# A change to a kernel

A Trainium2 kernel in raw Bass. Each change is traced through the code before it is run; then its result is given, and at the end why.

## The inputs

From the reference program:

~~~python
D_MODEL = 1024
BATCH = 1
SEQ = 256
DEPTH = 2
DEC_BATCH = 8
DEC_SEQ = 4
PAST_LEN = 2048
PAGE_SIZE = 128
N_A_LAYERS = DEPTH // 2
N_B_LAYERS = DEPTH - N_A_LAYERS
N_DENSE = (DEPTH + 1) // 2
N_MOE = DEPTH // 2
CONV_WIDTH = 31
N_HEADS = 16
HEAD_DIM = 64
N_KV_HEADS = 4
GROUP = N_HEADS // N_KV_HEADS
BLOCK = 64
TOP_N = 16
WINDOW = 512
CMP_HIDDEN = 2 * HEAD_DIM
FORCE_SCORE = 1e4
Q_BLOCK = 32
N_BUCKETS = 32
MAX_EXACT = N_BUCKETS // 2
MAX_DISTANCE = 128
D_FF = 2816
N_EXPERTS = 8
TOP_K_EXPERTS = 2
D_FF_EXPERT = 2816
KV_SLOTS = 6
PAGED_SLOTS = 4
EPS = 1e-6
NEG = -1e30
TINY = 1e-30
kernel_name = "yoco_conformer_conv_nsa_decoder_step"
~~~

The reference program's inputs, by name, type and shape:

~~~text
x_prompt: float32 [1, 256, 1024]
x_sample: float32 [8, 4, 1024]
cache_kv: float32 [160, 128, 4, 4, 64]
state_win_kv: float32 [8, 512, 2, 4, 64]
state_conv: float32 [1, 8, 30, 1024]
page_table: int32 [8, 16]
norm_mix: float32 [2, 1024]
norm_ffn: float32 [2, 1024]
norm_kv: float32 [1024]
norm_final: float32 [1024]
conv_w_pw1: float32 [1, 1024, 2048]
conv_b_pw1: float32 [1, 2048]
conv_w_dw: float32 [1, 31, 1024]
conv_b_dw: float32 [1, 1024]
conv_ln_g: float32 [1, 1024]
conv_ln_b: float32 [1, 1024]
conv_w_pw2: float32 [1, 1024, 1024]
conv_b_pw2: float32 [1, 1024]
w_kv: float32 [1024, 1536]
cmp_pos: float32 [2, 64, 64]
cmp_w1: float32 [2, 4096, 128]
cmp_w2: float32 [2, 128, 64]
nsa_w_in: float32 [1, 1024, 1072]
nsa_w_out: float32 [1, 1024, 1024]
rel_bias: float32 [32, 16]
ffn_w_gate: float32 [1, 1024, 2816]
ffn_w_up: float32 [1, 1024, 2816]
ffn_w_down: float32 [1, 2816, 1024]
moe_w_router: float32 [1, 1024, 8]
moe_w_gate: float32 [1, 8, 1024, 2816]
moe_w_up: float32 [1, 8, 1024, 2816]
moe_w_down: float32 [1, 8, 2816, 1024]
~~~

## The kernel

This version passes the check below. Parts that the changes do not touch are left out, as marked.

~~~python
import math
from contextlib import ExitStack
import numpy as np
import concourse.bass as bass
from concourse import mybir
F32 = mybir.dt.float32
I32 = mybir.dt.int32
ALU = mybir.AluOpType
ACT = mybir.ActivationFunctionType
AXX = mybir.AxisListType.X
P = 128
D = 1024
# ... lines 13 to 19 left out
NH, HD, NKV, G = 16, 64, 4, 4
KVC = NKV * HD
# ... lines 22 to 24 left out
NFREE = NBLK - 2
NBK = 32
DFF, FC = 2816, 22
NE = 8
GC = 3 * NH
EPS, NEG, TINY, FORCE = 1e-6, -1e30, 1e-30, 1e4
PAIRS = NB // 2
RING = 5
# ... lines 33 to 40 stand in the diff
    nf = np.maximum(n, 1).astype(np.float32)
    large = 16 + (np.log(nf / 16) / math.log(128 / 16) * 16).astype(np.int32)
    return np.where(n < 16, n, np.minimum(large, NBK - 1))
def constants():
    c = {}
    c["ident"] = np.eye(P)
    c["flip"] = np.eye(P)[::-1]
    y = np.arange(TOE)
    oh = np.zeros((NBK + 1, TOE))
# ... lines 50 to 53 left out
    q = np.arange(TP)
    ohc = np.zeros((NBK, 2, 4, P))
    mc = np.zeros((P, 2, 4))
    for qt in range(2):
        for n in range(4):
            d = q[qt * P:(qt + 1) * P] - (n * BLOCK + BLOCK - 1)
            ohc[bucket(d), qt, n, np.arange(P)] = 1
# ... lines 61 to 63 left out
    r = np.arange(P)
    rb, rh, rt = r // 64, (r // 4) % 16, r % 4
    def onehot(pos):
        m = np.zeros((4, NBK, len(pos)))
        for t in range(4):
            m[t, bucket(PAST + t - pos), np.arange(len(pos))] += 1
            m[t, NBK - 1] -= 1
        return m.reshape(P, -1)
    c["oh_smp"] = np.concatenate([onehot(np.arange(PAST - WIN, PAST)),
                                  onehot(PAST + np.arange(TSN) % TS),
                                  onehot(np.arange(NBLK) * BLOCK + BLOCK - 1)], 1)
    c["last_bucket"] = (np.arange(P) % NBK == NBK - 1).astype(float)[:, None]
    c["own_token"] = (np.arange(P)[:, None] // NBK == np.arange(4)[None]).astype(float)
    kb, kt = np.arange(TSN) // TS, np.arange(TSN) % TS
    mn = np.zeros((P, PAIRS, TSN))
    sel = np.zeros((TSN, PAIRS, P))
    for pr in range(PAIRS):
        mn[:, pr] = np.where((kb[None] == 2 * pr + rb[:, None]) & (kt[None] <= rt[:, None]), 0, NEG)
# ... lines 82 to 84 left out
    c["mask_win"] = np.where(np.arange(4)[None] >= rt[:, None], 0, NEG)
    c["row_head"] = (rh[:, None] == np.arange(16)[None]).astype(float)
    c["row_half"] = (rh[:, None] // 4 % 2 == np.arange(2)[None]).astype(float)
    c["same_kv"] = ((r[:, None] // 16 == r[None] // 16) & (rt[:, None] == rt[None])).astype(float)
    i = np.arange(NFREE)
    c["earlier"] = np.broadcast_to((i[None] < i[:, None]).reshape(1, -1), (P, NFREE * NFREE))
# ... lines 91 to 96 stand in the diff
def build(nc, a, out):
    ctx = ExitStack()
    with ctx:
        sem_names = {}
        def sem(name):
            if name not in sem_names:
                sem_names[name] = ctx.enter_context(nc.semaphore(name))
            return sem_names[name]
        base0 = ctx.enter_context(nc.sbuf_tensor("arena", [P, ARENA // 4], F32))
        cursor = [0]
        def view(off, *shape, parts=P):
            n = int(np.prod(shape))
# ... lines 109 to 115 left out
        def take(*shape, parts=P):
            off = cursor[0]
            cursor[0] += int(np.prod(shape))
            return view(off, *shape, parts=parts)
# ... lines 120 to 194 left out
        edge = take(NFREE)
# ... lines 196 to 200 left out
        biasc = take(2, 4, NH)
        wr = take(KD, NE)
        before = take(P)
# ... lines 204 to 209 stand in the diff
        ohtoe = take(TOE, parts=NBK + 1)
        rel33 = take(NH, parts=NBK + 1)
        ohcp = take(8, P, parts=NBK)
# ... lines 213 to 278 left out
        Ye = take(D)
# ... lines 280 to 297 left out
        rkB = take(3, NE, NE)
        HT = He.rearrange("p a b -> p (a b)")
        key8 = take(NE)
        rank8 = take(NE)
        place = take(2, NE)
        cap8 = take(NE)
        room8 = take(NE)
        sort8 = take(NE, NE)
# ... lines 306 to 314 left out
        Hs = sqflat[:, 0:8 * P].rearrange("p (a c) -> p a c", a=2)
        es = sqflat[:, 8 * P:16 * P].rearrange("p (a c) -> p a c", a=2)
# ... lines 317 to 322 left out
        zero = view(top_l0, D)
# ... lines 324 to 326 left out
        ps = ctx.enter_context(nc.psum_tensor("ps", [P, 8, 512], F32))
        xg_dram = nc.dram_tensor("xg_scratch", [(3 * NE + 2) * P, D], F32, kind="Internal").ap()
        yg_dram = nc.dram_tensor("yg_scratch", [3 * NE * P, D], F32, kind="Internal").ap()
# ... lines 330 to 334 left out
        def cols(w, c0, slot, n=256):
# ... lines 336 to 340 left out
        for j in range(4):
            for half in range(2):
                plan.append(lambda s, c=half * D + j * 256: cols(a["conv_w_pw1"][0], c, s))
        for u in range(11):
            for w in ("ffn_w_gate", "ffn_w_up"):
                plan.append(lambda s, w=w, c=u * 256: cols(a[w][0], c, s))
        for k in range(11):
            plan.append(rows2(a["ffn_w_down"][0], k))
        for j in range(6):
            plan.append(lambda s, c=j * 256: cols(a["w_kv"], c, s))
        def win_slot(s, pr, gg):
            w = a["nsa_w_in"][0]
            v = s.rearrange("p (k g q d) -> p k g q d", k=KD, g=2, q=2)
            return [(v[:, :, g2, q, :], w[:, c0:c0 + HD].rearrange("(k p) n -> p k n", p=P))
                    for q in range(2) for g2 in range(2)
                    for c0 in [512 * pr + 256 * q + HD * (2 * gg + g2)]]
        for pr in range(2):
            for gg in range(2):
                plan.append(lambda s, pr=pr, gg=gg: win_slot(s, pr, gg))
        def wout_slot(s, c0):
            w = a["nsa_w_out"][0][:, c0:c0 + 256].rearrange("(p q g d) n -> p q d g n", p=2, q=2, g=4)
            v = s.rearrange("x (p g n) -> x p g n", p=2, g=4)
            return [(v[64 * q:64 * q + 64, pr], w[pr, q]) for pr in range(2) for q in range(2)]
        for j in range(4):
            plan.append(lambda s, c=j * 256: wout_slot(s, c))
        NPRE = len(plan)
        full = [sem(f"ring_full{s}") for s in range(RING)]
        counts, need = [0] * RING, []
        for g, f in enumerate(plan):
            s = g % RING
            counts[s] += 16 * len(f(ring[:, s, :]))
            need.append((s, counts[s]))
        mfull = [(full[s], counts[s]) for s in range(RING)] + [(sem(f"kv_in{u}"), (PAIRS - 1) * (64 if u < 8 else 32))
                                                              for u in range(0, 10, 2)] + [(sem("kv_first0"), 4 * 64 + 32)]
        M0 = -(-NPRE // RING) * RING
# ... lines 376 to 383 stand in the diff
            def __call__(self, ins):
                self.n += 1
# ... lines 386 to 405 left out
        def kv_unit(eng, page, pr, u):
# ... lines 407 to 412 left out
            elif pr == 1 and u < 5:
                eng.wait_ge(sem("prompt_done"), 1)
            elif pr == 1:
# ... lines 416 to 432 left out
        def _(sp):
            def weights(g0, g1):
                for g in range(g0, g1):
                    if g >= RING:
                        sp.wait_ge(slot_used, g - RING + 1)
# ... lines 438 to 443 left out
            sp.dma_start(pagesI, a["page_table"].rearrange("b n -> (b n)").unsqueeze(0)).then_inc(sem("pt_in"), 16)
# ... lines 445 to 453 left out
            sp.wait_ge(slot_used, 8)
# ... lines 455 to 469 left out
            sp.wait_ge(sem("y_put"), YZERO)
# ... lines 471 to 479 left out
            def expert_slot(e, turn, k):
                slot = mslots[k % MRING]
                if k < 22:
                    w = a["moe_w_up" if k % 2 else "moe_w_gate"][0]
                    c0 = (k // 2) * 256
# ... lines 485 to 491 left out
            def expert_slots(e, turn, k0=0):
                for k in range(k0, 33):
                    last = k - MRING
                    sp.wait_ge(slot_used, turn * EPAD + (M0 + (4 * (last // 4) + 4 if 0 <= last < 20 else last + 1)))
                    expert_slot(e, turn, k)
            def experts(j, turn):
                e = sp.value_load(orderI[0:1, bass.ds(j, 1)], min_val=0, max_val=NE - 1)
                expert_slots(bass.ds(e, 1), turn)
            sp.wait_ge(sem("o_ready"), PAIRS)
            for k in range(MRING):
                if k < RING:
                    sp.wait_ge(slot_used, M0 + k - RING + 1)
# ... lines 504 to 520 left out
        def _(gp):
# ... lines 522 to 552 left out
            nc.gpsimd.memset(zero, 0.0).then_inc(sem("zero_made"), 1)
            gp.wait_ge(sem("zero_made"), 1)
            for b in range(3 * NE + 2):
                gp.dma_start(xg_dram[b * P:(b + 1) * P, :], zero).then_inc(sem("xg_zero"), 16)
            gp.wait_ge(sem("xg_zero"), 26 * 16)
            gp.wait_ge(sem("y_put"), YZERO)
# ... lines 559 to 579 left out
        def _(act):
# ... lines 581 to 613 left out
            for u in range(4):
                act.wait_ge(slot_used, START["pw1"] + 2 * u + 2)
# ... lines 616 to 622 left out
            def hidden_out(b):
                act.wait_ge(sem("cmp_used"), b + 1)
                bk = 2 * (b % 2)
                sc.activation(hid, ps[:, bk:bk + 2, 0:P], ACT.Copy).then_inc(sem("hid_ev"), 1)
# ... lines 627 to 633 left out
            def blocks_out(b):
                act.wait_ge(sem("co_mm"), b + 1)
                sc.activation(kcT[:, :, b, :], ps[:, 5, 0:2 * NBLK].rearrange("p (a b) -> p a b", a=2), ACT.Copy)
                sc.activation(vc[:, b, :], ps[0:NBLK, 5, 256:256 + KVC], ACT.Copy).then_inc(sem("co_ev"), 1)
# ... lines 638 to 640 left out
            for j in range(4):
                q = slice(32 * j, 32 * j + 1)
                ins = sc.activation(pz[q], ps[q, 6:8, 0:P], ACT.Copy)
            ins.then_inc(sem("pz_ready"), 1)
            act.wait_ge(sem("pb_mm"), 1)
            sc.activation(pbias, ps[:, 5, 254:256], ACT.Copy).then_inc(sem("pb_ready"), 1)
# ... lines 647 to 649 left out
            for b in range(1, NB - 1):
                hidden_out(b)
                if b == NB - 2:
                    act.wait_ge(sem("ln_sum"), 1)
                    sc.activation(rstd, ps[:, 6, 0:T], ACT.Copy, scale=1.0 / D).then_inc(sem("ln_mean"), 1)
# ... lines 655 to 659 left out
            for c in range(KD):
                if c % (KD // 2) == 0:
                    act.wait_ge(sem("ln_hat"), 1 + c // (KD // 2))
                sc.activation(xnT[:, c, :], acc[:, c, :], ACT.Silu, scale=vec[:, LNG + c:LNG + c + 1],
# ... lines 664 to 667 left out
                   .then_inc(sem("w1p_in"), 16)
                act.dma_start(w2[:, kvi, :], a["cmp_w2"][kvi]).then_inc(sem("w1p_in"), 16)
            act.wait_ge(sem("pw2_mm"), 4)
# ... lines 671 to 677 stand in the diff
                act.dma_start(dst, a[name].rearrange("p (a b) -> p a b", a=dst.shape[1])).then_inc(sem("in_att"), 16)
            for t in range(4):
                act.dma_start(rel4[32 * t:32 * t + 32, :], a["rel_bias"]).then_inc(sem("in_att"), 16)
            act.dma_start(wgate, a["nsa_w_in"][0][:, D:D + GC].rearrange("(k p) n -> p k n", p=P))\
               .then_inc(sem("in_att"), 16)
            act.dma_start(wr, a["moe_w_router"][0].rearrange("(k p) n -> p k n", p=P)).then_inc(sem("in_att"), 16)
            norm(1)
            hidden_act(NB - 1)
            def tails_out(j):
                act.wait_ge(sem("convo_mm"), j + 1)
                n, bk = (30 if j == 0 else 120), (2, 6, 2)[j]
                sc.activation(convo[0:n, j, :], ps[0:n, bk:bk + 2, :].rearrange("p a b -> p (a b)"), ACT.Copy)\
# ... lines 690 to 694 left out
            for u in range(11):
                act.wait_ge(slot_used, START["ffn"] + 2 * u + 2)
                if u >= 2:
                    act.wait_ge(sem("ffn_ev"), u - 1)
                bk = 4 * (u % 2)
                sc.activation(e0[:, u % 2], ps[:, bk:bk + 2, 0:T], ACT.Silu).then_inc(sem("ffn_exp"), 1)
# ... lines 701 to 708 stand in the diff
            act.wait_ge(sem("toe_ev"), 1)
            act.dma_start(toe_dram, toe).then_inc(sem("toe_out"), 16)
            act.wait_ge(sem("toe_out"), 16)
# ... lines 712 to 714 left out
            for j in range(6):
                act.wait_ge(slot_used, START["kv"] + j + 1)
                bk = 4 * (j % 2)
                sc.activation(kv[:, 0:2, j * KVC:(j + 1) * KVC], ps[:, bk:bk + 2, 0:KVC], ACT.Copy)
                for r in range(4):
                    c0 = j * KVC + r * HD
                    ins = sc.activation(kv[0:TSN, 2, c0:c0 + HD], ps[32 * r:32 * r + 32, bk + 2, 0:HD], ACT.Copy)
# ... lines 722 to 732 left out
            for s in range(2):
                act.wait_ge(sem("kt_mm"), s + 1)
                sc.activation(KT[:, s], ps[:, 4 + 2 * s:6 + 2 * s, 0:T], ACT.Copy).then_inc(sem("kt_ev"), 1)
# ... lines 736 to 740 left out
            for j in range(4):
                act.wait_ge(slot_used, START["win"] + j + 1)
# ... lines 743 to 756 left out
            sc.activation(part, ps[:, 0, 0:P], ACT.Copy).then_inc(sem("pch_ready"), 1)
            act.wait_ge(sem("pcmp_used"), 2)
            sc.activation(chid, ps[:, 1, 0:16], ACT.Silu, bias=pbias[:, 0:1])
            sc.activation(chidV, ps[:, 1, 16:32].rearrange("p (k n) -> p k n", k=NKV).unsqueeze(2).to_broadcast([P, NKV, NH, 4]),
                          ACT.Silu, bias=pbias[:, 1:2]).then_inc(sem("pch_ready"), 1)
# ... lines 762 to 772 left out
            def pa_turned(i):
                w, nk = i % 2, P * (i % 2 + 1)
                act.wait_ge(sem("pa_tr"), i + 2)
                sc.activation(PTp[:, w].rearrange("p (q i) c -> p q (i c)", q=2)[:, :, 0:2 * nk],
                              ps[:, 4:6, 0:2 * nk], ACT.Copy).then_inc(sem("pa_pt"), 1)
# ... lines 778 to 784 left out
            sc.activation(PTc, ps[0:64, 6, 0:2 * P].rearrange("p (a b) -> p a b", a=2), ACT.Copy).then_inc(sem("pa_pt"), 1)
# ... lines 786 to 796 left out
            for pr in range(PAIRS):
# ... lines 798 to 816 left out
                sc.activation(PTn, ps[0:TSN, 4, 0:3 * P].rearrange("p (a b) -> p a b", a=3), ACT.Copy)\
# ... lines 818 to 820 left out
            for t, (t0, n) in enumerate(TILES):
                act.wait_ge(sem("xr_mm"), t + 1)
                bk = 2 * (t % 2)
                sc.activation(Xn[0:n, t, :], ps[0:n, bk:bk + 2, :].rearrange("p a b -> p (a b)"), ACT.Copy)\
# ... lines 825 to 829 left out
            for t, (t0, n) in enumerate(TILES):
                act.wait_ge(sem("hn_mm"), t + 1)
                bk = 2 * (t % 2)
                sc.activation(hN[0:n, t, :], ps[0:n, bk:bk + 2, :].rearrange("p a b -> p (a b)"), ACT.Copy)\
                  .then_inc(sem("hn_ev"), 1)
            def rows_in(n):
                act.wait_ge(sem("xt_mm"), n)
                sc.activation(XeT, ps[:, 0:2, :].rearrange("p a (b c) -> p (a b) c", c=P), ACT.Copy).then_inc(sem("xe_ev"), 1)
            def next_rows(n):
                act.dma_start(XeN, xg_dram[bass.ds(n * P, P), :] if not isinstance(n, int) else xg_dram[n * P:(n + 1) * P, :])\
# ... lines 840 to 844 left out
            def experts(turn):
                for u in range(11):
                    v = turn * 11 + u
                    act.wait_ge(slot_used, turn * EPAD + (M0 + 2 * u + 2))
                    act.wait_ge(sem("gu_ev"), v + 1)
                    sc.activation(ee[:, u % 2], ps[:, 2 + u % 2, 0:2 * P], ACT.Silu).then_inc(sem("gu_exp"), 1)
# ... lines 851 to 899 stand in the diff
                act.wait_ge(sem("summed"), t + 1)
                sc.activation(Gs[0:n, t, 0, :], hN[0:n, t, :], ACT.Square, accum_out=ssq[0:n, t:t + 1])\
# ... lines 902 to 908 left out
        def _(dve):
# ... lines 910 to 977 left out
            every = rstd.unsqueeze(1).to_broadcast([P, KD // 2, T])
# ... lines 979 to 994 left out
            for u in range(11):
                dve.wait_ge(sem("ffn_exp"), u + 1)
                e, bk = e0[:, u % 2], 4 * (u % 2)
                v.tensor_tensor(Hf[:, 2 * u:2 * u + 2, :], e, ps[:, bk + 2:bk + 4, 0:T], ALU.mult)\
# ... lines 999 to 1005 stand in the diff
                            ownt.unsqueeze(1).unsqueeze(1).to_broadcast([P, 2, NH, 4]), ALU.mult)\
             .then_inc(sem("rb_ready"), 1)
# ... lines 1008 to 1013 left out
            for kvi in range(2):
                c0 = 80 * kvi
                first, second = (ident[:, c:c + 16].rearrange("p (b k) -> p k b", k=NKV) for c in (c0, c0 + 32))
                ins = v.tensor_tensor(fold[:, kvi, :].rearrange("p (k b) -> p k b", k=NKV), first, second, ALU.add)
# ... lines 1018 to 1022 left out
            link(v.tensor_tensor(biasc, ps[:, 4, 0:8 * NH].rearrange("p (a b c) -> p a b c", a=2, b=4),
                                 mneg.unsqueeze(3).to_broadcast([P, 2, 4, NH]), ALU.add))
# ... lines 1025 to 1034 left out
            for pr in range(PAIRS):
                dve.wait_ge(sem("gs_mm"), PAIRS)
                tmp = small[:, 16:64].rearrange("p (h b) -> p h b", h=NH)
                link(v.tensor_tensor(tmp, ps[:, 6, pr * GC:(pr + 1) * GC].rearrange("p (h b) -> p h b", h=NH),
                                     rowh.unsqueeze(2).to_broadcast([P, NH, 3]), ALU.mult))
# ... lines 1040 to 1049 left out
            def blocks_in():
# ... lines 1051 to 1054 left out
                v.tensor_tensor(Pc, Pc, mc.unsqueeze(3).to_broadcast([P, 2, NH, 4]), ALU.subtract)                 .then_inc(sem("pa_max"), 1)
            def blocks_out():
# ... lines 1057 to 1062 left out
                v.tensor_tensor(Pc, Pc, cs.unsqueeze(3).to_broadcast([P, 2, NH, 4]), ALU.mult).then_inc(sem("pa_p"), 1)
# ... lines 1064 to 1068 left out
            def back(i):
# ... lines 1070 to 1077 left out
                v.tensor_tensor(Sp[:, w, :, :, 0:nk], Sp[:, w, :, :, 0:nk],
                                each.unsqueeze(3).to_broadcast([P, 2, 2, nk]), ALU.mult).then_inc(sem("pa_p"), 1)
# ... lines 1080 to 1098 left out
            def blocks(pr):
# ... lines 1100 to 1102 left out
                v.tensor_reduce(sm[:, 0:1], x, AXX, ALU.max, negate=True).then_inc(sem("sc_max"), 1)
# ... lines 1104 to 1121 left out
            for pr in range(PAIRS):
# ... lines 1123 to 1145 left out
                v.tensor_reduce(sm[:, 4:5], smx[:, 5:7], AXX, ALU.max, negate=True).then_inc(sem("s_max"), 1)
# ... lines 1147 to 1172 left out
            for j in range(4):
                dve.wait_ge(slot_used, START["wout"] + j + 1)
# ... lines 1175 to 1184 left out
            v.tensor_reduce(m8[:, :, 0:1], lg, AXX, ALU.max, negate=True).then_inc(sem("rt_max"), 1)
            si, sj = lg.unsqueeze(3).to_broadcast([P, 3, NE, NE]), lg.unsqueeze(2).to_broadcast([P, 3, NE, NE])
            link(v.tensor_tensor(rkB, sj, si, ALU.is_equal))
            for t in range(3):
                ins = v.tensor_tensor(rkB[:, t], rkB[:, t], earl8.rearrange("p (a b) -> p a b", a=NE), ALU.mult)
            v.tensor_tensor(rkA, sj, si, ALU.is_gt)
            link(v.memset(small[:, 6:7], 0.0))
            link(v.tensor_tensor(rkA, rkA, rkB, ALU.add))
            link(v.tensor_reduce(rk8, rkA, AXX, ALU.add))
            v.tensor_scalar(mk8, rk8, 2.0, None, ALU.is_lt).then_inc(sem("mk_ready"), 1)
            dve.wait_ge(sem("mk_ready"), 1)
            v.memset(cap8[:, 0:1], float(P))
            v.memset(place[:, :, 0:1], 0.0)
            link(v.memset(pfx, 0.0))
            dve.wait_ge(sem("pfx_mm"), 1)
            v.tensor_copy(pfx[:, 0:2, :], ps[:, 5, 0:16].rearrange("p (t e) -> p t e", t=2))
            link(v.tensor_copy(pfx[0:TSN, 2, :], ps[0:TSN, 5, 16:24]))
# ... lines 1202 to 1223 stand in the diff
            link(v.tensor_tensor(place[:, 0], place[:, 1], cap8, ALU.add))
            link(v.tensor_tensor(far[:, 0], far[:, 0], far[:, 1], ALU.add))
            link(v.tensor_tensor(pfx, pfx, place[:, 0].unsqueeze(1).to_broadcast([P, 3, NE]), ALU.add))
            link(v.tensor_tensor(pfx, pfx, far[:, 0], ALU.add))
            for j in range(2):
                ins = v.tensor_scalar(pick[:, :, j, :], rk8, float(j), None, ALU.is_equal)
            link(ins)
            gath = rkA.rearrange("p t a b -> p t (a b)")[:, :, 0:2 * NE].rearrange("p t (j e) -> p t j e", j=2)
            link(v.tensor_tensor(gath, pick, pfx.unsqueeze(2).to_broadcast([P, 3, 2, NE]), ALU.mult))
            link(v.tensor_reduce(rid, gath, AXX, ALU.add))
            v.tensor_copy(ridI, rid.rearrange("p t j -> p (t j)")).then_inc(sem("rid_ready"), 1)
            row = place[0:1, 1]
            link(v.tensor_tensor(sort8[0:1], row.unsqueeze(1).to_broadcast([1, NE, NE]),
                                 erow[0:1].unsqueeze(2).to_broadcast([1, NE, NE]), ALU.is_equal))
            link(v.tensor_tensor(sort8[0:1], sort8[0:1], erow[0:1].unsqueeze(1).to_broadcast([1, NE, NE]), ALU.mult))
            link(v.tensor_reduce(order8[0:1], sort8[0:1], AXX, ALU.add))
# ... lines 1240 to 1242 left out
            link(v.tensor_reduce(m8[:, :, 1:2], pe8, AXX, ALU.add))
            link(v.reciprocal(m8[:, :, 1:2], m8[:, :, 1:2]))
            link(v.tensor_tensor(comb, pe8, m8[:, :, 1:2].to_broadcast([P, 3, NE]), ALU.mult))
            link(v.tensor_tensor(pick, pick, comb.unsqueeze(2).to_broadcast([P, 3, 2, NE]), ALU.mult))
            link(v.tensor_reduce(wgt, pick, AXX, ALU.add))
            link(v.tensor_tensor(key8, ps[:, 5, 24:32], cap8, ALU.subtract))
            link(v.tensor_reduce(flagf, key8, AXX, ALU.max))
            v.tensor_scalar(flag, flagf, 0.0, None, ALU.is_gt).then_inc(sem("flag_ready"), 1)
            def experts(e, turn):
                for u in range(11):
                    g = turn * 11 + u
                    dve.wait_ge(sem("gu_exp"), g + 1)
                    x, bk = ee[:, u % 2], 2 + u % 2
                    if u == 0:
                        dve.wait_ge(slot_used, turn * EPAD + M0)
                    v.tensor_tensor(He[:, 2 * u:2 * u + 2, :], x,
# ... lines 1259 to 1277 stand in the diff
                with dve.Fori(1, 3, 1) as r:
                    with dve.Fori(0, NE, 1) as e:
                        turn = r * NE + e
                        experts(e, turn)
# ... lines 1282 to 1297 left out
        def _(pe):
# ... lines 1299 to 1345 left out
            def gated(name, g0, units, first, second):
                for u in range(units):
# ... lines 1348 to 1350 left out
                    for j, off in enumerate((first, second)):
# ... lines 1352 to 1354 left out
                        ins.then_inc(slot_used, 1)
# ... lines 1356 to 1359 left out
            def hidden(b, d0, d1):
                if d0 == 0:
                    name, before = ("cmp_in0", 0) if b == 0 else ("cmp_inB", b // 2) if b % 2 else ("cmp_inA", b // 2 - 1)
                    pe.wait_ge(sem(name), (before + 1) * NPG * 16)
# ... lines 1364 to 1455 left out
            for k in range(11):
                w = slot(START["down"] + k).rearrange("p (k n) -> p k n", k=2)
                for kk in range(2):
                    for c in range(KD):
                        ins = mm(ps[:, c, 0:T], w[:, kk, c * P:(c + 1) * P], Hf[:, 2 * k + kk, :],
# ... lines 1461 to 1467 stand in the diff
                mm(ps[:, 4, j * NH:(j + 1) * NH], ohcp[:, j, :], rel33[0:NBK, :], start=True, stop=True)
            mm(ps[:, 5, 0:1], RB, lastb, start=True, stop=True).then_inc(sem("bias_mm"), 1)
            fresh.append(("norm_out", 2 * KD))
            for j in range(6):
# ... lines 1472 to 1486 left out
                ins.then_inc(slot_used, 1)
            pe.wait_ge(sem("kv_ev"), 6)
            for s in range(2):
                for pr in range(2):
                    for t, (t0, n) in enumerate(TILES):
                        c0 = (2 + 2 * s) * KVC + pr * P
                        ins = tr(ps[:, 4 + 2 * s + pr, t0:t0 + n], kv[0:n, t, c0:c0 + P], ident[0:n, 0:n])
                ins.then_inc(sem("kt_mm"), 1)
            pe.wait_ge(sem("xq_ready"), 1)
            for j in range(4):
# ... lines 1497 to 1502 left out
                ins.then_inc(slot_used, 1)
# ... lines 1504 to 1570 left out
            def pv(i):
# ... lines 1572 to 1579 left out
                for br in range(2):
                    for kt in range(qt + 1):
                        for q in range(2):
                            c0 = (3 + 2 * br) * KVC + (2 * pr + q) * HD
# ... lines 1584 to 1616 left out
            def ktr(pr, u):
# ... lines 1618 to 1624 left out
                for a2 in range(2):
                    for n in range(4):
                        c0 = k0 + n * KVC + a2 * P
# ... lines 1628 to 1707 left out
            for j in range(4):
# ... lines 1709 to 1711 left out
                ins.then_inc(slot_used, 1 if j < 3 else 1 + M0 - NPRE)
# ... lines 1713 to 1751 left out
            def eslot(turn, k):
                filled, first = mfull[k % MRING]
                pe.wait_ge(filled, turn * 48 + (first + 16 * (k // MRING + 1)))
                return mslots[k % MRING]
            def experts(turn):
                pe.wait_ge(sem("xe_ev"), turn + 1)
                for u in range(11):
                    pe.wait_ge(sem("gu_ev"), turn * 11 + (u + 1))
                    bk = 2 + u % 2
                    for j in range(2):
                        w = cols_view(eslot(turn, 2 * u + j))
                        for c in range(2):
                            dst = ps[:, bk, (2 * j + c) * P:(2 * j + c + 1) * P]
                            for k in range(KD):
                                ins = mm(dst, w[:, k, c * P:(c + 1) * P], XeT[:, k, :], start=(k == 0), stop=(k == KD - 1))
                        ins.then_inc(slot_used, 1)
                rows_in(turn + 2)
                pe.wait_ge(sem("y_ev"), turn + 1)
                pe.wait_ge(sem("gu_ev"), turn * 11 + 13)
                for k in range(11):
                    w = eslot(turn, 22 + k).rearrange("p (k n) -> p k n", k=2)
                    for kk in range(2):
                        for c in range(2):
                            ins = mm(ps[:, 4 + c, :], He[:, 2 * k + kk, :], w[:, kk, 512 * c:512 * (c + 1)],
                                     start=(k == 0 and kk == 0), stop=(k == 10 and kk == 1))
                    ins.then_inc(slot_used, 1 if k < 10 else 1 + EPAD - 33)
            pe.wait_ge(sem("hn_ev"), 3)
# ... lines 1779 to 1785 stand in the diff
                    pe.wait_ge(sem("gu_ev"), turn * 11 + (u + 3))
# ... lines 1787 to 1798 stand in the diff
                    return HT[:, c0:c0 + 32]
                pe.wait_ge(sem("xe_ev"), turn + 1)
                for u in range(11):
# ... lines 1802 to 1804 left out
                    for k in range(KD):
                        for j in range(4):
# ... lines 1807 to 1825 stand in the diff
                                ins = mm(ps[quarter(j), bk, 2 * P:4 * P], XeT[:, k, quarter(2)], (held, pair)[r][m][:, k, :],
                                         start=(k == 0), stop=(k == KD - 1), skip_group_check=True)
                        ins.then_inc(slot_used, 3)
                rows_in(turn + 2)
                pe.wait_ge(sem("y_ev"), turn + 1)
                for k in range(11):
                    if k == 1:
                        columns_out(10)
                    if k in (0, 10):
# ... lines 1835 to 1852 stand in the diff
                with pe.Fori(1, 3, 1) as r:
                    with pe.Fori(0, NE, 1) as e:
                        experts(r * NE + e)
# ... lines 1856 to 1874 left out
~~~

## The check

Each version is built for the chip and then run in the instruction-level simulator with its race detector on. The run must end, and the outputs must be finite and agree with the reference within bounds. A version can fail by a data race, a semaphore race, a deadlock, NaN or inf, wrong values, a read of memory that it has not written, or a refusal by the build. The simulator fills memory that was never written with NaN and refuses most reads of bytes that still belong to an earlier tile. The race detector takes semaphore waits and drains, with what follows from them, as order. Queue order serves between TensorE's matmuls and transposes, except in the row-tile case below; on another engine it does not order a compute instruction's write after an earlier compute instruction's read, whatever the distance. It also counts as data races, when nothing orders them, two engines on one PSUM bank and 32-partition quadrant, reads included; two matmuls from different row tiles of one tiling mode into one bank and quadrant; and two Pool instructions in which different Q7 cores both read or both write the same 16 partitions, the cores being counted from each operand's start partition. A wait on an engine's compute instruction covers its earlier compute instructions. Most reads of SBUF or PSUM bytes last written under another tensor's name are refused, padding included.

## Change 1, to the kernel above

~~~diff
--- before.py
+++ after.py
@@ -33,8 +33,12 @@
 SLOT = 2048
 EPAD = 33
 MRING = 11
-CAP = P - 32
-YZERO = 21 * 16
+CAPS = (128, 64, 128, 96, 96, 128, 96, 64)
+SMALL = [j for j in range(NE) if CAPS[j] < P]
+YZERO = (16 + len(SMALL)) * 16
+YPUT = [YZERO]
+for _c in CAPS:
+    YPUT.append(YPUT[-1] + 16 * (3 if _c == P else _c // 32))
 TOE = 2 * P + P - 1
 def bucket(dist):
     n = np.maximum(dist, 0)
@@ -91,6 +95,9 @@
     c["rank_edge"] = np.broadcast_to((i - (NFREE - 1 - (TOPN - 3))).reshape(1, -1), (P, NFREE))
     c["before"] = (np.arange(P)[:, None] < np.arange(P)[None]).astype(float)
     c["earlier8"] = np.broadcast_to((np.arange(8)[None] < np.arange(8)[:, None]).reshape(1, -1), (P, 64))
+    others = sorted(range(1, NE), key=lambda j: (-CAPS[j], j))
+    ranks = np.concatenate([np.arange(NE - 1), [P * j for j in others], [CAPS[j] for j in others]])
+    c["places"] = np.broadcast_to(ranks[None], (P, 3 * (NE - 1)))
     c["expert_row"] = np.broadcast_to(P * np.arange(NE)[None], (P, NE))
     c = {k: np.ascontiguousarray(v, np.float32) for k, v in c.items()}
     return c
@@ -204,6 +211,7 @@
         flip = take(P)
         earl8 = take(64)
         erow = take(NE)
+        ranked = take(3, NE - 1)
         assert cursor[0] * 4 <= ARENA
         C1 = CC - 2900
         cursor[0] = C1
@@ -376,8 +384,12 @@
         START = dict(pw1=0, ffn=8, down=30, kv=41, win=47, wout=51)
         assert START["wout"] + 4 == NPRE
         slot_used = sem("slot_used")
-        HROW = [(4 if u % 2 else 3 if u == 10 else 2) * P for u in range(11)]
-        HCOL = [(384 * (u // 2) + 128 * (u % 2), 384 * (u // 2) + 128 * (u % 2) + HROW[u] // 2) for u in range(11)]
+        def hrow(ng, u):
+            return P * (2 if ng == 2 else 4 if u % 2 else 3 if u == 10 else 2)
+        def hcol(ng, u):
+            return 128 * u if ng == 2 else 384 * (u // 2) + 128 * (u % 2)
+        def y_before(turn):
+            return YPUT[turn] if isinstance(turn, int) else turn * 48 + (YPUT[NE] - 48 * NE)
         class Link:
             def __init__(self, eng, name):
                 self.eng, self.sem, self.n, self.off = eng, sem(name), 0, None
@@ -671,7 +683,7 @@
             for dst, name in [(ohs, "oh_smp"), (lastb, "last_bucket"), (ownt, "own_token"), (maskw, "mask_win"),
                               (rowh, "row_head"), (rowhalf, "row_half"), (samekv, "same_kv"), (flip, "flip"),
                               (ohtoe, "oh_toe"), (rel33[0:NBK, :], "rel_bias"),
-                              (before, "before"), (earl8, "earlier8"), (erow, "expert_row"), (edge, "rank_edge")]:
+                              (before, "before"), (earl8, "earlier8"), (erow, "expert_row"), (ranked.rearrange("p a b -> p (a b)"), "places"), (edge, "rank_edge")]:
                 act.dma_start(dst, a[name]).then_inc(sem("in_att"), 16)
             for dst, name in [(maskn, "mask_new"), (rowt, "row_token"), (earlier, "earlier"), (ohcp, "oh_cmp_p"),
                               (maskc, "mask_cmp_p")]:
@@ -701,8 +713,8 @@
             act.wait_ge(sem("zero_made"), 1)
             for b in range(NE, 3 * NE):
                 act.dma_start(yg_dram[b * P:(b + 1) * P, :], zero).then_inc(sem("y_put"), 16)
-            for b in (1, 2, 4, 5, 7):
-                act.dma_start(yg_dram[b * P + CAP:(b + 1) * P, :], zero[0:P - CAP]).then_inc(sem("y_put"), 16)
+            for b in SMALL:
+                act.dma_start(yg_dram[b * P + CAPS[b]:(b + 1) * P, :], zero[0:P - CAPS[b]]).then_inc(sem("y_put"), 16)
             norm(2)
             act.wait_ge(sem("toe_mm"), 1)
             sc.activation(toe, ps[0:NH, 3, 0:TOE], ACT.Copy).then_inc(sem("toe_ev"), 1)
@@ -851,49 +863,48 @@
                 rows_in(turn + 2)
                 next_rows(turn + 2)
                 act.wait_ge(slot_used, turn * EPAD + (M0 + 33))
-                act.wait_ge(sem("y_put"), turn * 48 + YZERO)
+                act.wait_ge(sem("y_put"), y_before(turn))
                 sc.activation(Ye, ps[:, 4:6, :].rearrange("p a b -> p (a b)"), ACT.Copy).then_inc(sem("y_ev"), 1)
                 act.wait_ge(sem("y_ev"), turn + 2)
                 for r0, n in ((0, 48), (48, 48), (96, 32)):
                     act.dma_start(yg_dram[bass.ds(turn * P + r0, n), :], Ye[r0:r0 + n, :]).then_inc(sem("y_put"), 16)
-            def fewer(n, turn):
+            def fewer(n, turn, ng):
                 def columns_in(u):
-                    c0, c1 = HCOL[u]
+                    c0, cn = hcol(ng, u), hrow(ng, u) // 2
                     act.wait_ge(sem("ht_mm"), n * 11 + (u + 1))
-                    sc.activation(HT[:, c0:c1], ps[:, 7, 64:64 + c1 - c0], ACT.Copy).then_inc(sem("ht_ev"), 1)
+                    sc.activation(HT[:, c0:c0 + cn], ps[:, 7, 64:64 + cn], ACT.Copy).then_inc(sem("ht_ev"), 1)
                 for u in range(11):
                     if u:
                         columns_in(u - 1)
-                    act.wait_ge(slot_used, turn * EPAD + (M0 + (2 * u + 2 if u % 2 or u == 10 else 2 * u + 1)))
+                    act.wait_ge(slot_used, turn * EPAD + (M0 + (2 * u + 1 if ng == 3 and u % 2 == 0 and u < 10 else 2 * u + 2)))
                     act.wait_ge(sem("gu_ev"), turn * 11 + (u + 1))
-                    sc.activation(es[64:, u % 2, 0:HROW[u]], ps[0:64, 2 + u % 2, 0:HROW[u]], ACT.Silu)\
+                    sc.activation(es[64:, u % 2, 0:hrow(ng, u)], ps[0:64, 2 + u % 2, 0:hrow(ng, u)], ACT.Silu)\
                       .then_inc(sem("gu_exp"), 1)
                 rows_in(turn + 2)
                 next_rows(turn + 2)
                 columns_in(10)
                 act.wait_ge(slot_used, turn * EPAD + (M0 + 33))
-                act.wait_ge(sem("y_put"), turn * 48 + YZERO)
-                y = Ye[:, 0:3 * 256].rearrange("p (g c) -> p g c", g=3)
-                sc.activation(y, ps[:, 4:7, 0:256], ACT.Copy).then_inc(sem("y_ev"), 1)
+                act.wait_ge(sem("y_put"), y_before(turn))
+                y = Ye[:, 0:ng * 256].rearrange("p (g c) -> p g c", g=ng)
+                sc.activation(y, ps[:, 4:4 + ng, 0:256], ACT.Copy).then_inc(sem("y_ev"), 1)
                 act.wait_ge(sem("y_ev"), turn + 2)
-                for g in range(3):
+                for g in range(ng):
                     act.dma_start(yg_dram[bass.ds(turn * P + 32 * g, 32), :].rearrange("t (j c) -> j t c", j=4), y[:, g, :])\
                        .then_inc(sem("y_put"), 16)
-            with act.Fori(0, 2, 1) as h:
-                experts(h * 3)
-                with act.Fori(0, 2, 1) as s:
-                    fewer(h * 2 + s, h * 3 + (s + 1))
-            experts(6)
-            fewer(4, 7)
+            for j in range(NE):
+                if CAPS[j] == P:
+                    experts(j)
+                else:
+                    fewer(SMALL.index(j), j, CAPS[j] // 32)
             act.wait_ge(sem("flag_ready"), 1)
             over = act.value_load(flag[0:1, 0:1], min_val=0, max_val=1)
             with act.If(over):
                 with act.Fori(1, 3, 1) as r:
                     with act.Fori(0, NE, 1) as e:
                         experts(r * NE + e)
-                act.wait_ge(sem("y_put"), YZERO + 3 * NE * 48)
+                act.wait_ge(sem("y_put"), YPUT[NE] + 2 * NE * 48)
                 act.wait_ge(sem("xe_in"), (3 * NE + 2) * 16)
-            act.wait_ge(sem("y_put"), YZERO + NE * 48)
+            act.wait_ge(sem("y_put"), YPUT[NE])
             act.wait_ge(sem("xe_in"), (NE + 2) * 16)
             act.sem_inc(sem("y_all"), 1)
             for t, (t0, n) in enumerate(TILES):
@@ -999,7 +1010,7 @@
                  .then_inc(sem("ffn_ev"), 1)
             dve.wait_ge(slot_used, START["down"] + 11)
             link(v.tensor_tensor(hT, hT, ps[:, :, 0:T], ALU.add))
-            dve.wait_ge(sem("in_att"), 25 * 16)
+            dve.wait_ge(sem("in_att"), 26 * 16)
             v.memset(rel33[NBK:NBK + 1, :], NEG)
             v.tensor_tensor(RB.rearrange("p (b h t) -> p b h t", b=2, h=NH),
                             rel4.unsqueeze(1).unsqueeze(3).to_broadcast([P, 2, NH, 4]),
@@ -1202,22 +1213,20 @@
             count = ps[:, 5, 24:32]
             link(v.scalar_tensor_tensor(out=key8, in0=count, scalar=float(NE * P), in1=erow, op0=ALU.mult, op1=ALU.subtract))
             others = slice(1, NE)
-            order = sort8[:, others, others]
-            link(v.tensor_tensor(order, key8[:, others].unsqueeze(1).to_broadcast([P, NE - 1, NE - 1]),
-                                 key8[:, others].unsqueeze(2).to_broadcast([P, NE - 1, NE - 1]), ALU.is_gt))
-            r7, c7, k7, first, second = (x[:, others] for x in (rank8, cap8, key8, place[:, 0], place[:, 1]))
-            link(v.tensor_reduce(r7, order, AXX, ALU.add))
-            v.tensor_scalar(c7, r7, 2.0, float(P - CAP), ALU.is_lt, ALU.mult)
-            v.tensor_scalar(second, r7, 0.0, 4.0, ALU.is_equal, ALU.mult)
-            v.tensor_scalar(k7, r7, 1.0, 6.0, ALU.is_equal, ALU.mult)
-            link(v.scalar_tensor_tensor(out=first, in0=r7, scalar=4.0, in1=r7, op0=ALU.is_ge, op1=ALU.add))
-            v.tensor_scalar(c7, c7, float(CAP), None, ALU.add)
-            v.tensor_tensor(k7, k7, second, ALU.add)
-            link(v.scalar_tensor_tensor(out=first, in0=r7, scalar=6.0, in1=first, op0=ALU.is_ge, op1=ALU.add))
+            order, key7 = sort8[:, others, others], key8[:, others]
+            link(v.tensor_tensor(order, key7.unsqueeze(1).to_broadcast([P, NE - 1, NE - 1]),
+                                 key7.unsqueeze(2).to_broadcast([P, NE - 1, NE - 1]), ALU.is_gt))
+            link(v.tensor_reduce(rank8[:, others], order, AXX, ALU.add))
+            link(v.tensor_tensor(order, rank8[:, others].unsqueeze(2).to_broadcast([P, NE - 1, NE - 1]),
+                                 ranked[:, 0].unsqueeze(1).to_broadcast([P, NE - 1, NE - 1]), ALU.is_equal))
+            picked = rkB.rearrange("p t a b -> p (t a b)")[:, 0:2 * (NE - 1) ** 2].rearrange("p (i a b) -> p i a b", i=2, a=NE - 1)
+            for i in range(2):
+                ins = v.tensor_tensor(picked[:, i], order, ranked[:, 1 + i].unsqueeze(1).to_broadcast([P, NE - 1, NE - 1]), ALU.mult)
+            link(ins)
+            v.tensor_reduce(cap8[:, others], picked[:, 1], AXX, ALU.add)
+            link(v.tensor_reduce(place[:, 1, others], picked[:, 0], AXX, ALU.add))
             v.tensor_scalar(room8, cap8, -1.0, float(NE * P), ALU.mult, ALU.add)
-            link(v.scalar_tensor_tensor(out=first, in0=first, scalar=-1.0, in1=k7, op0=ALU.add, op1=ALU.add))
             link(v.tensor_tensor(pfx, pfx, cap8.unsqueeze(1).to_broadcast([P, 3, NE]), ALU.subtract))
-            link(v.tensor_scalar(place[:, 1], place[:, 0], float(P), None, ALU.mult))
             link(v.tensor_scalar(far[:, 1], pfx, float(P), float((NE - 1) * P), ALU.is_ge, ALU.mult))
             link(v.scalar_tensor_tensor(out=far[:, 0], in0=pfx, scalar=0.0, in1=room8.unsqueeze(1).to_broadcast([P, 3, NE]),
                                         op0=ALU.is_ge, op1=ALU.mult))
@@ -1259,19 +1268,18 @@
                                     ps[:, bk, 2 * P:].rearrange("p (a b) -> p a b", a=2), ALU.mult)\
                      .then_inc(sem("gu_ev"), 1)
             link(v.memset(Hs[0:64], 0.0))
-            def fewer(n, turn):
+            def fewer(n, turn, ng):
                 for u in range(11):
                     dve.wait_ge(sem("gu_exp"), turn * 11 + (u + 1))
                     if u >= 2:
                         dve.wait_ge(sem("ht_mm"), n * 11 + (u - 1))
-                    v.tensor_tensor(Hs[64:, u % 2, 0:HROW[u]], es[64:, u % 2, 0:HROW[u]], ps[64:, 2 + u % 2, 0:HROW[u]],
+                    v.tensor_tensor(Hs[64:, u % 2, 0:hrow(ng, u)], es[64:, u % 2, 0:hrow(ng, u)], ps[64:, 2 + u % 2, 0:hrow(ng, u)],
                                     ALU.mult).then_inc(sem("gu_ev"), 1)
-            with dve.Fori(0, 2, 1) as h:
-                experts(h, h * 3)
-                with dve.Fori(0, 2, 1) as s:
-                    fewer(h * 2 + s, h * 3 + (s + 1))
-            experts(2, 6)
-            fewer(4, 7)
+            for j in range(NE):
+                if CAPS[j] == P:
+                    experts(j, j)
+                else:
+                    fewer(SMALL.index(j), j, CAPS[j] // 32)
             dve.wait_ge(sem("flag_ready"), 1)
             over = dve.value_load(flag[0:1, 0:1], min_val=0, max_val=1)
             with dve.If(over):
@@ -1461,7 +1469,7 @@
                                  start=(k == 0 and kk == 0), stop=(k == 10 and kk == 1))
                 ins.then_inc(slot_used, 1)
             norm_sums(2, acc)
-            pe.wait_ge(sem("in_att"), 25 * 16)
+            pe.wait_ge(sem("in_att"), 26 * 16)
             pe.wait_ge(sem("rb_ready"), 1)
             mm(ps[0:NH, 3, 0:TOE], rel33, ohtoe, start=True, stop=True).then_inc(sem("toe_mm"), 1)
             for j in range(8):
@@ -1779,7 +1787,7 @@
             rows_in(1)
             pe.sem_inc(sem("y_ev"), 1)
             pe.sem_inc(sem("gu_ev"), 2)
-            def fewer(n, turn):
+            def fewer(n, turn, ng):
                 def quarter(j):
                     return slice(32 * j, 32 * j + 32)
                 def columns_out(u):
@@ -1787,12 +1795,14 @@
                     if u:
                         pe.wait_ge(sem("ht_ev"), n * 11 + u)
                     tr(ps[:, 7, 0:P], Hs[:, u % 2, 0:P], ident)
-                    for b in range(1, HROW[u] // P):
+                    for b in range(1, hrow(ng, u) // P):
                         ins = tr(ps[:, 7, 64 + 64 * b:2 * 64 + 64 * b], Hs[64:, u % 2, b * P:(b + 1) * P], ident[64:, 64:])
                     ins.then_inc(sem("ht_mm"), 1)
                 def rows(g, u, kk):
                     c0 = 384 * (u // 2)
-                    if u == 10:
+                    if ng == 2:
+                        c0 = 128 * u + 64 * kk + 32 * g
+                    elif u == 10:
                         c0 += 64 * kk + 32 * g if g < 2 else 2 * 64 + 32 * kk
                     else:
                         c0 += 2 * 64 * (u % 2) + 64 * kk + 32 * g if g < 2 else 4 * 64 + 64 * kk + 32 * (u % 2)
@@ -1807,19 +1817,21 @@
                             m, g = divmod(j, 2)
                             ins = mm(ps[quarter(j), bk, 0:2 * P], XeT[:, k, quarter(g)], pair[m][:, k, :], start=(k == 0),
                                      stop=(k == KD - 1), skip_group_check=True)
-                    if u % 2 == 0 and u < 10:
+                    if ng == 2:
+                        ins.then_inc(slot_used, 2)
+                    elif u % 2 == 0 and u < 10:
                         ins.then_inc(slot_used, 1)
                         held = pair
                     if u:
                         columns_out(u - 1)
-                    if u == 10:
+                    if ng == 3 and u == 10:
                         for k in range(KD):
                             for j in range(4):
                                 m, h = divmod(j, 2)
                                 ins = mm(ps[quarter(j), bk, 2 * P:3 * P], XeT[:, k, quarter(2)], pair[m][:, k, h * P:(h + 1) * P],
                                          start=(k == 0), stop=(k == KD - 1), skip_group_check=True)
                         ins.then_inc(slot_used, 2)
-                    elif u % 2:
+                    elif ng == 3 and u % 2:
                         for k in range(KD):
                             for j in range(4):
                                 m, r = divmod(j, 2)
@@ -1835,18 +1847,17 @@
                         pe.wait_ge(sem("ht_ev"), n * 11 + (10 if k == 0 else 11))
                     w = eslot(turn, 22 + k).rearrange("p (k n) -> p k n", k=2)
                     for kk in range(2):
-                        for g in range(3):
+                        for g in range(ng):
                             for j in range(4):
                                 ins = mm(ps[quarter(j), 4 + g, 0:256], rows(g, k, kk),
                                          w[:, kk, 256 * j:256 * (j + 1)], start=(k == 0 and kk == 0), stop=(k == 10 and kk == 1),
                                          skip_group_check=True)
                     ins.then_inc(slot_used, 1 if k < 10 else 1 + EPAD - 33)
-            with pe.Fori(0, 2, 1) as h:
-                experts(h * 3)
-                with pe.Fori(0, 2, 1) as s:
-                    fewer(h * 2 + s, h * 3 + (s + 1))
-            experts(6)
-            fewer(4, 7)
+            for j in range(NE):
+                if CAPS[j] == P:
+                    experts(j)
+                else:
+                    fewer(SMALL.index(j), j, CAPS[j] // 32)
             pe.wait_ge(sem("flag_ready"), 1)
             over = pe.value_load(flag[0:1, 0:1], min_val=0, max_val=1)
             with pe.If(over):
~~~

### Trace

1. The hunks in order.
 - Constants: `CAP` gives way to `CAPS`, `SMALL`, `YZERO` and `YPUT`.
 - Host: a new table `places`, [128, 21].
 - Arena: `ranked = take(3, NE - 1)`, 84 bytes, placed after `erow`.
 - `HROW`/`HCOL` become `hrow(ng,u)`/`hcol(ng,u)`, and `y_before` is added.
 - ACT: one more `in_att` DMA, zero stores for `SMALL`, and `experts`/`fewer` with `ng` and int turns.
 - DVE: `in_att` 26*16, a new capacity/place computation in `rkB`, and `fewer` with `ng`.
 - PE: `in_att` 26*16, an `ng == 2` path in `fewer`, `slot_used` +2, and unrolled turns.

2. Constants. `SMALL` = [1,3,4,6,7], so `YZERO` = (16+5)*16 = 336. The zero stores are 16 blocks (8 to 23) plus 5 tails, 21 DMAs = 336. `YPUT` = 336, 384, 416, 464, 512, 560, 608, 656, 688. Tail sizes: `zero[0:64]` for block 1, matching rows 192 to 255; `zero[0:32]` for block 3. The shapes agree.

3. Does `y_put` reach every wait? Turn 0 is full: three DMAs, 336→384. Turn 1 has ng=2: two DMAs, 416 = `YPUT[2]`. Turn 4 has ng=3: 512→560. Turn 7 has ng=2: 656→688. For register turns, `turn * 48 + (688 - 384)` gives 688 at turn 8, and the wait after 16 further turns is 688 + 768, which equals `YPUT[NE] + 2 * NE * 48`. Each wait needs every put so far, so no partial completion can satisfy it, as the Trainium skill's DMA page requires. `Ye` is therefore free when rewritten.

4. `in_att`. Previously 14 + 5 + 4 + 1 + 1 = 25 DMAs; now 26. Both printed waits (DVE and PE) say 26*16. DVE reads `ranked` long after its wait, so the table has landed. The destination `ranked.rearrange(...)` is [128,21] and so is the source. Any other wait on `in_att` would be in left-out lines.

5. Arena: 84 bytes more against `assert cursor[0] * 4 <= ARENA`. ARENA and most takes are left out, so the total cannot be formed. The growth is small.

6. Is the DVE placement computation right and ordered? `key8` = 1024*count − 128*e is distinct for each expert. `order[a,b] = key[b] > key[a]`, and the reduce gives ranks 0..6. That reduce is linked, so rewriting `order` as `rank[a] == b` comes after its read. `picked` uses 2*49 = 98 of the 192 floats of `rkB`. The last reader of `rkB`, `link(v.tensor_tensor(rkA, rkA, rkB, ALU.add))`, was linked. Both products are covered by `link(ins)`, since a wait on an engine's compute instruction covers its earlier compute instructions. `cap8` is reduced unlinked, but the following `link` on `place[:, 1, others]` covers it before `room8` reads it.

7. Entries 0: `cap8[:, 0:1]` = 128, and `place[:, :, 0:1]` = 0 from the memset before the linked `pfx` memset. The old code rewrote all of `place[:, 1]`; the new one leaves column 0 at 0, which is the same value. `place[:, 0]` is later rewritten whole from `place[:, 1]` and `cap8`. No unwritten bytes are read.

8. Values. `others` sorted = [2,5,3,4,6,1,7] with caps 128,128,96,96,96,64,64. The expert of rank 0 goes to row 256 with cap 128, and rank 6 to row 896 with cap 64. `place[:,1]` is a permutation of `erow`, so the `sort8` inversion still gives each turn's expert. A token at prefix p ≥ cap gets place + cap + (p−cap) + (1024−cap) = 1024 + place + (p−cap); once p−cap ≥ 128 another 896 moves it to the next block. An expert can receive at most 288 tokens, and 64+128+128 = 320 holds them. `flag` compares count with `cap8`, so overflow takes the existing loop.

9. PE `fewer` with ng=2, unit 0: quarters 0 and 1 hold gate for groups 0 and 1, quarters 2 and 3 hold up. ACT moves `ps[0:64, 2, 0:256]` to `es[64:]`; DVE writes `Hs[64:, 0, 0:256]`. `columns_out` transposes 0:128 in full (columns 64..127 useful) and one further block into 128..191. ACT copies 64..191 to `HT[:, 0:128]`. `rows` reads 128u + 64kk + 32g, which is that layout. At u=10 it is 1280..1407, inside HT's 2816. `ins` is defined because `range(1, 2)` has one trip.

10. ng=3 unchanged? For u=5, `hrow`=512 and `hcol`=896, as the old table. For u=10: 384 and 1920..2111, again as before. `held` is set on even units only under ng=3, and read only there.

11. `slot_used`. ng=2: +2 per unit gives 22, then 11 gives 33. ng=3: 1+3 per pair, five pairs, then 2, again 22. ACT waits 2u+2 under ng=2, exactly the value after unit u. For ng=3 even u<10 it waits 2u+1. Could SP stall? Loading slot 11 (last=0) needs 4, reached after units 0 and 1, which use slots 0..3. For last=19 it needs 20, after unit 9; last=20 needs 21, and unit 10 brings 22. Loading k needs only slots up to k−8, so the ring moves on.

12. `ht_mm`/`ht_ev`: n = 0..4 for turns 1,3,4,6,7 in order, 11 increments each, so n*11 is contiguous. At k=0 PE waits n*11+10, covering HT units 0..9; at k=10 it waits 11. `columns_out(10)` at k=1 feeds ACT's `columns_in(10)`. No cycle appears.

13. Turn boundaries now differ: 0 full, 1 small, 2 full, 3 and 4 small, 5 full, 6 and 7 small. Full after small: DVE writes `He` (aliased by HT) only after `slot_used >= turn*EPAD + M0`, past every down matmul. Small after full: ACT's first HT write follows its unit-0 `slot_used` wait in the new turn, also past them. `es`, slot 0: its last use is unit 10; PE's `turn * 11 + (u + 3)` wait at u=10, or the 13 in `experts`, precedes the next turn's `slot_used`. `Hs` for u≥2 has its `ht_mm` wait, and earlier units follow through ACT and PE.

14. PSUM. ng=2 down uses banks 4 and 5, guarded by `y_ev` turn+1; ACT reads `ps[:, 4:6, 0:256]` after M0+33. Bank 7 is guarded by `ht_ev`. Banks 2 and 3 are guarded by `gu_ev`. Lines 1802 to 1804 are left out. The quarters in one bank are column tiles with the full contraction, so no row-tile pair arises.

15. Int turns: `experts(6)` and `fewer(4,7)` already passed ints through `bass.ds`, and `next_rows` has an int branch. DVE's `experts(e, turn)` never uses `e`. Removed `Fori` blocks took no explicit waits with them.

16. Weighing: every count, layout and reuse printed is consistent. The riskiest new access is the 64-row path's HT write and read, closed by `ht_mm`/`ht_ev` and by `c0 = 128 * u + 64 * kk + 32 * g` matching `hcol`. The arena limit and hidden uses of `CAP` or `in_att` remain unseen. The forecast is a pass.

Verdict before the run: it passes the check (chance of passing: 86 in 100).

### Result

The version passed the check. It also gave the right result on a Trainium2 chip.

## Why change 1 passed

A near version failed with a semaphore race:

~~~text
SemaphoreRace: DVE (I-6029) waits for semaphore $181 in_att >= 400, which can be met by Activation (I-4278) (incremented it to 16), Activation (I-4279) (incremented it to 32), Activation (I-4280) (incremented it to 48), Activation (I-4281) (incremented it to 64), Activation (I-4282) (incremented it to 80), Activation (I-4283) (incremented it to 96), Activation (I-4284) (incremented it to 112), Activation (I-4285) (incremented it to 128), Activation (I-4286) (incremented it to 144), Activation (I-4287) (incremented it to 160), Activation (I-4288) (incremented it to 176), Activation (I-4289) (incremented it to 192), Activation (I-4290) (incremented it to 208), Activation (I-4291) (incremented  [cut]
~~~

From that version to this one:

~~~diff
--- before.py
+++ after.py
@@ -1011,5 +1011,5 @@
             dve.wait_ge(slot_used, START["down"] + 11)
             link(v.tensor_tensor(hT, hT, ps[:, :, 0:T], ALU.add))
-            dve.wait_ge(sem("in_att"), 25 * 16)
+            dve.wait_ge(sem("in_att"), 26 * 16)
             v.memset(rel33[NBK:NBK + 1, :], NEG)
             v.tensor_tensor(RB.rearrange("p (b h t) -> p b h t", b=2, h=NH),
@@ -1470,5 +1470,5 @@
                 ins.then_inc(slot_used, 1)
             norm_sums(2, acc)
-            pe.wait_ge(sem("in_att"), 25 * 16)
+            pe.wait_ge(sem("in_att"), 26 * 16)
             pe.wait_ge(sem("rb_ready"), 1)
             mm(ps[0:NH, 3, 0:TOE], rel33, ohtoe, start=True, stop=True).then_inc(sem("toe_mm"), 1)
~~~

The added `ranked` table is one more DMA that increments `in_att`, on the semaphore that DVE and PE wait on once for all these loads. The first list now holds 15 tables, followed by 5 more, 4 copies of `rel_bias`, `wgate` and `wr`: 26 DMAs, 416 in all. Both `dve.wait_ge(sem("in_att"), 26 * 16)` and the same line on `pe` ask for the full total, so only all the loads together can satisfy them.

The near version kept `25 * 16` in both places. Its message names the DVE wait `in_att >= 400` and lists the Activation DMAs whose increments can meet it. With 416 available, increments from different sets of DMAs can add up to 400 while some table is still in flight. DVE could then go on to read an operand that has not landed. The message does not name PE's equal wait; it likely has the same fault.

The deciding rule comes from a skill page and the message. The Trainium skill's DMA page says that DMAs finish independently over up to 16 engines, and that an intermediate semaphore value does not tell which bytes have landed. The checker reports such a wait as a race when an increment that it did not count is ordered neither after the wait nor after the increments that it counted, as with these loads. In the kernel before the change, 25 loads matched `25 * 16`, which was the full total.

The trace in hindsight. The forecast was right. Step 4 decided it: it recounted 14 + 5 + 4 + 1 + 1 = 25 loads, added one, and matched both waits against 26, which is exactly where the near version broke. The `YPUT` chain from 336 to 688, 22 `slot_used` increments before the down slots, 98 of 192 floats in `rkB` and 84 bytes for `ranked` all hold. Steps 4, 5 and 14 leaned on left-out lines: another wait on `in_att`, the arena total, and lines in PE's unit loop. The pass settles in the checker that the arena fits and that no unseen wait on `in_att` was left short in a way that races.

To carry over. When a change adds a DMA to a group of loads that share one semaphore, recount the group's increments and check that every engine's wait for the whole group names the new full total. A wait left at the old total can be met while one load is still in flight.
